# A change to a kernel

A Trainium2 kernel in raw Bass. Each change is traced through the code before it is run; then its result is given, and at the end why.

## The inputs

From the reference program:

~~~python
D_MODEL = 1024
BATCH = 1
SEQ = 512
DEPTH = 2
CTX_LEN = 256
GRID_W = 64
N_BRANCH = 4
BRANCH_W = D_MODEL // N_BRANCH
MLA_HEADS = 4
MLA_NOPE = 64
MLA_ROPE = 32
MLA_V = 64
MLA_Q_LORA = 256
MLA_KV_LORA = 128
ML_HEADS = 4
ML_DH = 64
ML_CONV = 3
ML_CHUNK = 64
GLA_HEADS = 4
GLA_DK = 32
GLA_DV = 64
GLA_RANK = 16
GLA_TAU = 16.0
GLA_CHUNK = 64
DIFF_HEADS = 4
DIFF_DQK = 32
DIFF_DV = 64
ROPE_DIM = 32
ROPE_BASE = 10000.0
Q_BLOCK = 128
N_EXPERTS = 16
EC_CAPACITY = 2
EXPERT_FF = 1408
NEG_BIG = -1e30
EPS = 1e-6
MLA_COLS = (MLA_Q_LORA, MLA_KV_LORA, MLA_ROPE)
ML_COLS = (2 * ML_HEADS * ML_DH, ML_HEADS * ML_DH, ML_HEADS * ML_DH, 2 * ML_HEADS, 2 * ML_HEADS)
GLA_COLS = (GLA_HEADS * GLA_DK, GLA_HEADS * GLA_DK, GLA_HEADS * GLA_DV, GLA_HEADS * GLA_DV, 2 * GLA_RANK)
DIFF_COLS = (DIFF_HEADS * 2 * DIFF_DQK, DIFF_HEADS * 2 * DIFF_DQK, DIFF_HEADS * DIFF_DV)
MIXER_COLS = (sum(MLA_COLS), sum(ML_COLS), sum(GLA_COLS), sum(DIFF_COLS))
N_IN = sum(MIXER_COLS)
~~~

The reference program's inputs, by name, type and shape:

~~~text
x: float32 [1, 512, 1024]
c: float32 [1, 1024]
ctx: float32 [1, 256, 1024]
c_ctx: float32 [1024]
w_ada: float32 [2, 1024, 6144]
b_ada: float32 [2, 6144]
g_mix_pre: float32 [2, 1024]
g_mix_post: float32 [2, 1024]
g_ffn_pre: float32 [2, 1024]
g_ffn_post: float32 [2, 1024]
w_in: float32 [2, 1024, 3024]
g_q_lat: float32 [2, 256]
w_uq: float32 [2, 256, 384]
g_kv_lat: float32 [2, 128]
w_ukv: float32 [2, 128, 512]
w_conv: float32 [2, 3, 512]
b_conv: float32 [2, 512]
b_igate: float32 [2, 2, 4]
b_fgate: float32 [2, 2, 4]
g_mlstm_out: float32 [2, 256]
w_alpha2: float32 [2, 2, 16, 128]
b_alpha: float32 [2, 2, 128]
g_gla_out: float32 [2, 256]
diff_lambda: float32 [2, 4, 32]
g_diff_out: float32 [2, 256]
w_branch: float32 [2, 4, 256, 1024]
w_gate: float32 [2, 1024, 4096]
b_gate: float32 [2, 4096]
w_out: float32 [2, 1024, 1024]
w_router: float32 [2, 1024, 16]
w_e_gate: float32 [2, 16, 1024, 1408]
w_e_up: float32 [2, 16, 1024, 1408]
w_e_down: float32 [2, 16, 1408, 1024]
~~~

## The kernel

This version passes the check below. Parts that the changes do not touch are left out, as marked.

~~~python
import math
from contextlib import ExitStack
import numpy as np
import concourse.bass as bass
from concourse import mybir
F32 = mybir.dt.float32
ALU = mybir.AluOpType
AF = mybir.ActivationFunctionType
AX = mybir.AxisListType
P = 128
D = 1024
KD = D // P
CTX, LAT = 256, 512
T = CTX + LAT
NT = T // P
CT = CTX // P
DEPTH = 2
# ... lines 18 to 20 left out
CAP_L, CAP_C = 2 * LAT // NE, 2 * CTX // NE
# ... lines 22 to 24 left out
SLOTS = 3
SLOT = KD * 512
# ... lines 27 to 65 left out
def constants():
    c = np.zeros((P, CONST_W), np.float32)
    def put(name, a):
# ... lines 69 to 91 left out
        self.eng, self.sems, self.own = eng, sems, own
# ... lines 93 to 102 left out
    def nth(self, name, by=1):
        return self.value(name, by)
# ... lines 105 to 110 left out
def hybrid_layers(nc, I, out, stop=None):
    ctx = ExitStack()
    with ctx:
        def sb(name, cols):
            return ctx.enter_context(nc.sbuf_tensor(name, [P, cols], F32))
# ... lines 116 to 118 left out
        ring = sb("ring", SLOTS * SLOT)
# ... lines 120 to 135 left out
        psum = ctx.enter_context(nc.psum_tensor("psum", [P, 4096], F32))
        banks = [psum[:, i * 512:(i + 1) * 512] for i in range(8)]
        def cc(name):
            s, w = CO[name]
            return const[:, s:s + w]
# ... lines 141 to 143 left out
        ident, ones = cc("ident"), cc("ones")
        names = ["dve_order", "act_order", "pool_order", "a_done", "a_free", "d_done", "d_free", "x_free", "row_free", "pv_done",
                 "g_done", "g_free", "s_done", "s_free", "t_done", "t_free", "wbr0", "wbr1", "x_saved", "x_back", "ml_stored", "ml_bc0", "ml_bc1", "ml_bc2", "ml_bc3",
                 "const_in", "pack_in", "x_in", "w_in0", "w_in1", "w_in2", "w_ht", "w_xn0", "w_xn1", "w_half", "out_done", "x_new", "amod",
                 "silc", "sc_zero", "mod", "mrow", "ssq", "ms", "rt", "xn", "mla_q", "mla_c", "mla_kr", "mla_r", "mla_n", "mla_tm", "mla_kv", "mla_rope",
                 "att_max", "att_p", "att_a", "hs_ms", "hs_rt", "branch_done", "y_ready", "ml_raw", "ml_conv", "ml_qk", "ml_x",
# ... lines 150 to 156 stand in the diff
                l, p = divmod(int(name[3:]), PIECES_ADA)
                return 512, I["w_ada"][l, p]
            if name[:2] == "mg":
# ... lines 160 to 165 left out
            c0 = sum(W_IN_SPLIT[:i])
# ... lines 167 to 179 left out
        SHARED = {0: (0, 0), 5: (0, 1), 1: (1, 0), 6: (1, 1), 2: (2, 0)}
# ... lines 181 to 183 left out
        rings = {"a": [(0, (0, 1, 2, 6, 7))], "d": [(0, (3, 4, 5))], "g": [(0, (6, 7))], "t": [(0, (6, 7))]}
# ... lines 185 to 187 left out
        def score_bank(maps, i):
            if maps == 2:
                return psum[:, 0:2048].rearrange("p (m t) -> p m t", m=2)
            at = (0, 6)[i % 2]
            return psum[:, at * 512:at * 512 + T].unsqueeze(1)
        def segs(L, queries=False):
            return [(CTX, LAT)] if (L == DEPTH - 1 and queries) else [(CTX, LAT), (0, CTX)]
        def qtiles(L):
            return list(range(CT if L == DEPTH - 1 else 0, NT))
        def chunks(L):
            return range(CTX if L == DEPTH - 1 else 0, T, 256)
        def unit(L, u):
# ... lines 200 to 202 left out
            else:
                dt, x = divmod(r, len(chunks(L)))
            return n_, dt, chunks(L)[x]
        def branch_units(L):
            return KD * len(chunks(L))
        def ml_quota(L):
            m = (branch_units(L) - ML_GAP - ML_END) // 4
            assert 4 * m + ML_GAP + ML_END == branch_units(L)
            head = [sum(j == k * NT // m for k in range(m)) for j in range(NT)]
            return head * 4
        MG_ROWS = 6
        def xn_first(L):
# ... lines 215 to 224 stand in the diff
        def df_quota(L):
            q = [1] * 8 + [2] * 11 + [1] * 5 if len(chunks(L)) == 3 else [1] * 10 + [2, 1, 2, 1, 2, 1]
            assert DF_GAP + sum(q) + DF_END + PER_CHUNK == 2 * branch_units(L)
            return q
        def df_chunk(L, i, ago):
            x, r = divmod(i + 1 - ago, PER_CHUNK)
            return x - 1 if r == 0 and 0 < x <= len(chunks(L)) else None
        def ready_at(L, x):
            return sum(len(chunks(l)) for l in range(L)) + x + 1
        def area(start, cols):
            assert start + cols <= WORK_W, (start, cols)
            return work[:, start:start + cols]
        def views(spec):
            at, d = 0, {}
# ... lines 239 to 274 left out
        m_bc = [m_sc, area(RAW + 4 * T + NT * 260, 2 * T), area(RAW + 6 * T + NT * 260, 2 * T), area(RAW + 8 * T + NT * 260, 2 * T)]
        m_bc = [x.rearrange("p (d t) -> p d t", d=2) for x in m_bc]
# ... lines 277 to 294 stand in the diff
        d_y = area(6 * T, NT * 256).rearrange("p (t c) -> p t c", t=NT)
        d_sc = area(8 * T, NT * 256)
# ... lines 297 to 345 left out
        s_ge = small[:, 376:400].rearrange("p (d c) -> p d c", d=2)
# ... lines 347 to 355 left out
        def parts(n, cap):
# ... lines 357 to 363 left out
        def _(pe):
            c = Order(pe, sems, None)
            st = {"a": 0, "d": 0, "g": 0, "s": 0, "t": 0, "unit": 0}
            def job(kind):
                n = st[kind]
                start, of = rings[kind][-1]
                if n - start >= len(of):
                    pe.wait_ge(sems[kind + "_free"], n - len(of) + 1)
                st[kind] = n + 1
                return ring_bank(kind, n)
            def ring(kind, of):
                pe.wait_ge(sems[kind + "_free"], st[kind])
                rings[kind].append((st[kind], of))
            def all_free(kind):
                pe.wait_ge(sems[kind + "_free"], st[kind])
# ... lines 379 to 381 left out
            def stir(kind, n):
                start, of = rings[kind][-1]
                if st[kind] - start >= len(of):
                    pe.wait_ge(sems[kind + "_free"], st[kind] - len(of) + 1)
                stir_bank(ring_bank(kind, st[kind]), n)
# ... lines 387 to 421 left out
            def ada_rows(q):
# ... lines 423 to 426 left out
                for k in range(KD):
                    at = 32 * (k % 4)
# ... lines 429 to 431 left out
            def ada_rows2(q):
                b = job("a")
                for i in range(2):
# ... lines 435 to 437 left out
                    for k in range(KD):
                        at = 32 * (k % 4)
# ... lines 440 to 458 left out
            def merge_units(L, count):
                for _ in range(count):
                    n_, dt, off = unit(L, st["unit"])
                    st["unit"] += 1
                    half, d4 = divmod(dt, 4)
                    n = PIECE[L, f"mg{n_}{half}"]
                    m = 2 * n_ + half
                    if n_ == 3 and dt == 0:
                        pe.wait_ge(sems["df_ready"], ready_at(L, (off - chunks(L)[0]) // 256))
                    if d4 == 0 and off == chunks(L)[0]:
                        if half == 0 and n_ < 3:
                            pe.wait_ge(sems["branch_done"], 4 * L + n_ + 1)
                        weights(n)
                        pe.wait_ge(sems[f"wbr{m % 2}"], 16 * (4 * L + m // 2 + 1))
                    w = slot(n)
                    b = job("g")
                    for k in range(KD):
                        pe.matmul(b[:, 0:256], w[:, k, d4 * P:(d4 + 1) * P], HT[:, k, off:off + 256], start=(k == 0), stop=(k == KD - 1))
                    for i in range(2):
                        ins = pe.matmul(b[:, 256:512], wbr[:, m % 2, i, d4 * P:(d4 + 1) * P], YT[:, n_ % 2, i, off:off + 256],
                                        start=(i == 0), stop=(i == 1))
                    ins.then_inc(sems["g_done"], 1)
                    if d4 == 3 and off == chunks(L)[-1]:
                        used(n, "g")
# ... lines 483 to 518 left out
                        pe.wait_ge(sems["d_free"], marks["turned", off][1])
# ... lines 520 to 543 left out
                    ins.then_inc(sems["d_done"], 1)
# ... lines 545 to 550 left out
                ins.then_inc(sems["d_done"], 1)
# ... lines 552 to 575 left out
            def attention(L, items, maps, q, k, p, PT, v):
                def scores(i, it):
                    n = sum(n for _, n in key_pieces(it[1]))
                    if st["s"] >= groups:
                        pe.wait_ge(sems["s_free"], st["s"] - groups + 1)
                    st["s"] += 1
                    b = score_bank(maps, i)
                    for at in range(0, n, 512):
                        ln = min(n - at, 512)
                        for m in range(maps):
                            ins = pe.matmul(b[:, m, at:at + ln], q(it, m), k(it, m, at, ln), start=True, stop=True)
                    ins.then_inc(sems["s_done"], 1)
                def turn(i, it):
# ... lines 589 to 591 left out
                    keys = range(sum(n for _, n in key_pieces(it[1])) // P)
# ... lines 593 to 595 left out
                def weigh(i, it):
                    pe.wait_ge(sems["d_free"], marks["T", L, maps, it])
                    b = job("d")
                    keys = range(sum(n for _, n in key_pieces(it[1])) // P)
# ... lines 600 to 602 left out
                    ins.then_inc(sems["d_done"], 1)
                pe.wait_ge(sems["s_free"], st["s"])
# ... lines 605 to 629 left out
                pe.wait_ge(sems["s_free"], st["s"])
# ... lines 631 to 634 left out
            def mlstm(L):
# ... lines 636 to 652 left out
                for part, src in enumerate((m_g, m_F)):
                    for d in range(2):
                        for t in range(NT):
                            at = part * 96 + (d * NT + t) * 8
                            ins = pe.transpose(b[:, at:at + 8], src[0:8, d, t * P:(t + 1) * P], ident[0:8, 0:8])
                ins.then_inc(sems["d_done"], 1)
                pe.wait_ge(sems["ml_qk"], c.nth("ml_qk"))
                quota = ml_quota(L)
                def products(h, j):
                    hp = (h % 2) * 64
                    for off, n in (QS if j < CT else QS[:1]):
                        b = job("d")
                        pe.matmul(b[:, 0:n], m_qk[hp:hp + 64, 2 + h // 2, j * P:(j + 1) * P],
                                       m_qk[hp:hp + 64, h // 2, off:off + n], start=True, stop=True).then_inc(sems["d_done"], 1)
                for h in range(4):
                    products(h, 0)
                    for j in range(NT):
# ... lines 670 to 678 left out
                        for d in range(2):
                            ts = ml_tiles(L, d, j)
# ... lines 681 to 689 left out
            def gla(L):
# ... lines 691 to 695 left out
                for off, n in QS:
# ... lines 697 to 700 left out
                weights(n0 + 1)
                w = slot(n0 + 1)
                for t in range(NT):
# ... lines 704 to 753 stand in the diff
                ring("g", (6, 7))
            def diff(L):
# ... lines 756 to 766 left out
                merge_units(L, DF_GAP)
# ... lines 768 to 785 left out
            def merge(L):
# ... lines 787 to 803 left out
                def route(t):
# ... lines 805 to 809 left out
                    if t == QT[-1]:
                        ins.then_inc(sems["d_done"], 1)
# ... lines 812 to 848 left out
            def moe(L):
                pe.wait_ge(sems["aff"], c.nth("aff"))
                for off, n in QS:
# ... lines 852 to 854 left out
                    ins.then_inc(sems["d_done"], 1)
# ... lines 856 to 867 left out
                ins.then_inc(sems["d_done"], 1)
# ... lines 869 to 873 left out
                pe.wait_ge(sems["a_free"], st["a"])
                pe.wait_ge(sems["d_free"], st["d"])
                pe.wait_ge(sems["t_free"], st["t"])
# ... lines 877 to 891 left out
                    pe.wait_ge(sems["rows_in"], c.nth("rows_in", 16))
# ... lines 893 to 896 left out
                    ins.then_inc(sems["rows_t"], 1)
# ... lines 898 to 931 left out
                            ins.then_inc(sems["gu"], 1)
                    def turn_hidden(g):
                        pe.wait_ge(sems["hid"], c.nth("hid"))
# ... lines 935 to 940 left out
                        ins.then_inc(sems["hid_t"], 1)
                    def down(i):
                        if two or i == 2:
                            pe.wait_ge(sems["hid_f"], c.nth("hid_f"))
# ... lines 945 to 963 left out
                        ins.then_inc(sems["ys"], 1)
                    pe.wait_ge(sems["xs"], c.nth("xs"))
# ... lines 966 to 970 left out
                        pe.wait_ge(sems["ys_a"], c.nth("ys_a"))
                        pe.wait_ge(sems["ys_d"], c.nth("ys_d"))
# ... lines 973 to 978 left out
                        pe.wait_ge(sems["sel_c"], c.nth("sel_c"))
# ... lines 980 to 982 left out
                        pe.wait_ge(sems["hid_f"], c.nth("hid_f"))
# ... lines 984 to 989 left out
                        pe.wait_ge(sems["hid_f"], c.nth("hid_f"))
# ... lines 991 to 993 left out
                        pe.wait_ge(sems["ys_a"], c.nth("ys_a"))
                        pe.wait_ge(sems["ys_d"], c.nth("ys_d"))
# ... lines 996 to 1003 left out
                    ins.then_inc(sems["sel_t"], 1)
# ... lines 1005 to 1014 left out
                    ins.then_inc(sems["fsum"], 1)
# ... lines 1016 to 1040 left out
                pe.wait_ge(sems["ys_a"], c.nth("ys_a"))
                pe.wait_ge(sems["ys_d"], c.nth("ys_d"))
# ... lines 1043 to 1046 left out
            for L in range(DEPTH):
                SEG, QS, QT = segs(L), segs(L, True), qtiles(L)
# ... lines 1049 to 1069 left out
                            pe.wait_ge(sems["fsum_free"], c.nth("fsum_free", 2))
# ... lines 1071 to 1078 left out
        def _(act):
            c = Order(act, sems, "act_order")
            st = {"unit": 0}
            def do(*a, **kw):
                c.seq(act.activation(*a, **kw))
            def copy(dst, src):
                c.seq(act.activation(dst, src, AF.Copy))
            def bank():
                return ring_bank("a", c.n["a_done"] - 1)
# ... lines 1088 to 1117 left out
            def gates(L, count):
                for _ in range(count):
                    n_, dt, off = unit(L, st["unit"])
                    st["unit"] += 1
                    n = c.nth("g_done")
                    act.wait_ge(sems["g_done"], n)
                    if n > 2:
                        act.wait_ge(sems["g_free"], n - 2)
                    do(gb[:, n % 2, :], ring_bank("g", n - 1)[:, 0:256], AF.Tanh, scale=0.5, bias=pk("b_gate")[:, n_ * 8 + dt:n_ * 8 + dt + 1])
                    act.sem_inc(sems["gate"], 1)
# ... lines 1128 to 1227 left out
            def softmax(L, items, maps, p, scale):
                for i, it in enumerate(items):
                    if maps == 1 and L == 0 and i >= 3:
                        ada_step(i - 3)
                    if i >= 2:
                        act.wait_ge(sems["d_done"], marks[("T", L, maps, items[i - 2])])
# ... lines 1234 to 1236 left out
                    for m in range(maps):
                        do(p(i % 2, m)[:, 0:n], b[:, m, 0:n], AF.Exp, scale=scale,
                           bias=s_nb[:, i % 2, m:m + 1], accum_out=s_sum[:, i % 2, m:m + 1])
# ... lines 1240 to 1256 left out
            def mlstm(L):
                for i in range(4):
                    for off, n in (QS if i < 2 else SEG):
                        act.wait_ge(sems["a_done"], c.nth("a_done"))
                        b = bank()
                        at = 1 if off == 0 else 259
# ... lines 1263 to 1284 left out
                quota = ml_quota(L)
                for h in range(4):
                    act.wait_ge(sems[f"ml_bc{h}"], c.nth(f"ml_bc{h}", 16))
                    for j in range(NT):
# ... lines 1289 to 1291 left out
                        for d in range(2):
                            for a, z in ml_runs(L, d, j):
                                do(m_W[:, j % 2, d, a:z], m_bc[h][:, d, a:z], AF.Exp, scale=-1.0,
                                   bias=m_gE[:, (d * NT + j) * 8 + 4 * d + h:(d * NT + j) * 8 + 4 * d + h + 1])
# ... lines 1296 to 1300 left out
            def gla(L):
# ... lines 1302 to 1312 left out
                for off, n in SEG:
                    act.wait_ge(sems["a_done"], c.nth("a_done"))
                    b = bank()
                    copy(g_k[:, off:off + n], b[:, 0:n])
                    act.sem_inc(sems["a_free"], 1)
                for t in range(NT):
                    act.wait_ge(sems["a_done"], c.nth("a_done"))
                    b = bank()
                    copy(g_v[:, t, :], b[:, 0:256])
                    if t in QT:
                        do(YT[:, 0, t // 3, (t % 3) * 256:(t % 3) * 256 + 256], b[:, 256:512], AF.Silu)
                    act.sem_inc(sems["a_free"], 1)
                for d in range(2):
                    for off, n in SEG:
                        act.wait_ge(sems["a_done"], c.nth("a_done"))
                        b = bank()
# ... lines 1329 to 1350 stand in the diff
                do(s_lam[:, 2:4], s_lam[:, 0:2], AF.Exp)
                act.sem_inc(sems["lam_e"], 1)
# ... lines 1353 to 1363 left out
                gates(L, DF_GAP)
# ... lines 1365 to 1414 left out
            def moe(L):
# ... lines 1416 to 1424 left out
                def hidden(g):
                    act.wait_ge(sems["gu"], c.nth("gu"))
# ... lines 1427 to 1432 left out
                    act.sem_inc(sems["silu"], 1)
                    c.nth("gu")
                def turned(g):
                    act.wait_ge(sems["hid_t"], c.nth("hid_t"))
                    n = min(4, NF - 4 * g)
                    copy(e_hidT[:, 4 * g:4 * g + n, 0:cap], banks[(4, 5, 4)[g]][:, 0:n * cap].rearrange("p (f j) -> p f j", f=n))
                    act.sem_inc(sems["hid_f"], 1)
                def expert(last):
# ... lines 1441 to 1451 left out
                    act.wait_ge(sems["ys"], c.nth("ys", 3))
                    do(e_ys[0:CAP_L, 0:512], banks[6][0:CAP_L, :], AF.Copy, scale=s_sel[0:CAP_L, 1, 0:1])
                    for q in range(2 if cap != 64 else 0):
                        do(e_ys[CAP_L:CAPS, 256 * q:256 * q + 256], banks[4][32 * q:32 * q + CAP_C, 0:256], AF.Copy,
                           scale=s_sel[32 * q:32 * q + CAP_C, 1, 1:2])
                    act.sem_inc(sems["ys_a"], 1)
                act.sem_inc(sems["ys_a"], 1)
# ... lines 1459 to 1467 left out
                for x in range(n + 2 * more):
                    if x < n:
                        t = order[x]
                        if x < 2:
                            act.wait_ge(sems["fsum"], c.nth("fsum"))
# ... lines 1473 to 1492 left out
            for L in range(DEPTH):
                SEG, QS, QT = segs(L), segs(L, True), qtiles(L)
# ... lines 1495 to 1518 left out
        def _(dve):
# ... lines 1520 to 1522 left out
            def bank():
                return ring_bank("d", c.n["d_done"] - 1)
            def tt(o_, a, b, op):
                S(dve.tensor_tensor(o_, a, b, op))
            def ts(o_, a, s1, op0, s2=None, op1=None):
                if op1 is None:
                    S(dve.tensor_scalar(o_, a, s1, None, op0))
                else:
                    S(dve.tensor_scalar(o_, a, s1, s2, op0, op1))
            def copy(o_, a):
                S(dve.tensor_copy(o_, a))
            def stt(o_, a, s, b, op0, op1):
                S(dve.scalar_tensor_tensor(out=o_, in0=a, scalar=s, in1=b, op0=op0, op1=op1))
            def scan(o_, a, b, init, op0, op1):
                S(dve.tensor_tensor_scan(o_, a, b, init, op0, op1))
# ... lines 1538 to 1574 left out
                    dve.sem_inc(sems["fsum_free"], 1)
                tt(o_x[:, t, :], o_x[:, t, :], y[:, t, :], ALU.add)
                dve.sem_inc(sems["x_new"], 1)
            def merged(L, count):
                for _ in range(count):
                    n_, dt, off = unit(L, st["unit"])
                    st["unit"] += 1
                    n = c.nth("gate")
                    dve.wait_ge(sems["gate"], n)
                    m = mT[:, dt, off:off + 256]
                    stt(m if n_ == 0 else pb, gb[:, n % 2, :], 1.0, ring_bank("g", n - 1)[:, 256:512], ALU.add, ALU.mult)
                    dve.sem_inc(sems["g_free"], 1)
                    if n_ > 0:
                        tt(m, m, pb, ALU.add)
# ... lines 1589 to 1643 left out
                        dve.wait_ge(sems["d_done"], c.nth("d_done"))
                        b = bank()
                        copy(PT(i % 2)[:, at:at + ln], b[:, 0:ln])
                        dve.sem_inc(sems["d_free"], 1)
                def result(i, it):
                    dve.wait_ge(sems["d_done"], c.nth("d_done"))
# ... lines 1650 to 1652 left out
                    dve.sem_inc(sems["d_free"], 1)
# ... lines 1654 to 1710 left out
                    dve.wait_ge(sems["d_done"], c.nth("d_done"))
                    b = bank()
                    ts(YT[:, br % 2, i, chunks(L)[x]:chunks(L)[x] + 256], b[:, 0:256], gain[:, i:i + 1], ALU.mult, 0.5 * factor, ALU.mult)
                    dve.sem_inc(sems["d_free"], 1)
                dve.sem_inc(sems["df_ready"], 1)
            def finish(L, br, y, gain, factor=1.0, units=0):
                dve.sem_inc(sems["y_ready"], 1)
                merged(L, units)
                for i in range(2):
                    for off, n in QS:
                        dve.wait_ge(sems["d_done"], c.nth("d_done"))
# ... lines 1722 to 1727 left out
                        dve.sem_inc(sems["d_free"], 1)
                dve.sem_inc(sems["branch_done"], 1)
            def mla(L):
                dve.wait_ge(sems["mla_r"], c.nth("mla_r"))
                S(dve.reciprocal(s_lat[:, 0, QT[0]:NT], s_lat[:, 0, QT[0]:NT]))
                def queries(t):
                    dve.wait_ge(sems["d_done"], c.nth("d_done"))
                    b = bank()
                    ts(a_qtm[:, t, :, :], b[:, 0:384].rearrange("p (h c) -> p h c", h=4), s_lat[:, 0, t:t + 1], ALU.mult)
                    dve.sem_inc(sems["d_free"], 1)
                    if t >= CT:
                        rope(a_qtm[:, t, :, 64:96], t, 4, a_tmp)
                first = [t for t in QT if t >= CT]
# ... lines 1741 to 1744 left out
                dve.wait_ge(sems["d_done"], c.nth("d_done"))
                b = bank()
                copy(a_kr, b[:, 0:NT * 32].rearrange("p (t c) -> p t c", t=NT))
                dve.sem_inc(sems["d_free"], 1)
# ... lines 1749 to 1762 left out
            def mlstm(L):
# ... lines 1764 to 1768 left out
                for i in range(4):
                    for off, n in (QS if i < 2 else SEG):
                        at = 0 if off == 0 else 258
# ... lines 1772 to 1783 left out
                for d in range(2):
# ... lines 1785 to 1789 left out
                    def last():
# ... lines 1791 to 1801 left out
                dve.wait_ge(sems["d_done"], c.nth("d_done"))
                b = bank()
                copy(m_gE, b[:, 0:192])
                dve.sem_inc(sems["d_free"], 1)
                dve.sem_inc(sems["ml_e"], 1)
                merged(L, ML_GAP - ML_EARLY)
                quota = ml_quota(L)
                for h in range(4):
                    for j in range(NT):
                        qk = {}
                        for off, n in (QS if j < CT else QS[:1]):
                            dve.wait_ge(sems["d_done"], c.nth("d_done"))
# ... lines 1814 to 1823 left out
                        for _ in qk:
                            dve.sem_inc(sems["d_free"], 1)
# ... lines 1826 to 1830 left out
                    for d in range(2):
# ... lines 1832 to 1837 left out
                        rb = m_den[:, 1, 0:nq].unsqueeze(2).to_broadcast([P, nq, 64])
# ... lines 1839 to 1846 left out
                merged(L, quota[-1])
                head_norm(m_y, m_sc)
                gated(m_y, 1)
                finish(L, 1, m_y, pk("g_ml"), 1.0, ML_END)
            def gated(y, br):
# ... lines 1852 to 1919 stand in the diff
                            copy(g_y[:, t, :], b[:, 0:256])
# ... lines 1921 to 1926 stand in the diff
            def diff(L):
                lam0 = 0.8 - 0.6 * math.exp(-0.3 * L)
                lv = pk("lam")
                for i in range(2):
                    tt(s_l[:, 32 * i:32 * i + 32], lv[:, 64 * i:64 * i + 32], lv[:, 64 * i + 32:64 * i + 64], ALU.mult)
                    S(dve.tensor_reduce(s_lam[:, i:i + 1], s_l[:, 32 * i:32 * i + 32], AX.X, ALU.add))
                dve.sem_inc(sems["lam_p"], 1)
                dve.wait_ge(sems["lam_e"], c.nth("lam_e"))
                stt(s_lam[:, 4:5], s_lam[:, 2:3], lam0, s_lam[:, 3:4], ALU.add, ALU.subtract)
                ts(s_lam[:, 5:6], s_lam[:, 4:5], -1.0, ALU.mult)
# ... lines 1937 to 1949 left out
                last = len(chunks(L)) - 1
# ... lines 1951 to 1954 left out
            def merge(L):
# ... lines 1956 to 1959 left out
                dve.wait_ge(sems["grow"], c.nth("grow", len(QS)))
# ... lines 1961 to 1970 left out
            def route(L):
                t0, nq = QT[0], len(QT)
                dve.wait_ge(sems["d_done"], c.nth("d_done"))
# ... lines 1974 to 1978 left out
                dve.sem_inc(sems["d_free"], 1)
# ... lines 1980 to 1985 left out
                for off, n in QS:
                    dve.wait_ge(sems["d_done"], c.nth("d_done"))
                    b = bank()
                    copy(e_affT[0:NE, off:off + n], b[0:NE, 0:n])
                    dve.sem_inc(sems["d_free"], 1)
# ... lines 1991 to 2010 left out
                dve.wait_ge(sems["d_done"], c.nth("d_done"))
                b = bank()
                copy(e_pos[:, t0:NT, :], b[:, t0 * NE:NT * NE].rearrange("p (t e) -> p t e", t=nq))
                dve.sem_inc(sems["d_free"], 1)
            def moe(L):
# ... lines 2016 to 2042 left out
                def tokens():
                    dve.wait_ge(sems["rows_t"], c.nth("rows_t"))
                    for off, n in QS:
                        j, at, cp = (0, 0, CAP_L) if off else (1, CAP_L, CAP_C)
# ... lines 2047 to 2052 left out
                    dve.sem_inc(sems["xs"], 1)
                def hidden(g):
                    dve.wait_ge(sems["silu"], c.nth("silu"))
                    dve.wait_ge(sems["gu"], c.nth("gu", 2))
# ... lines 2057 to 2061 left out
                        dve.sem_inc(sems["hid_f"], 1)
# ... lines 2063 to 2066 left out
                        dve.sem_inc(sems["hid"], 1)
# ... lines 2068 to 2074 left out
                        dve.wait_ge(sems["sel_t"], c.nth("sel_t"))
                        copy(selT[0:CAP_L, :, :], banks[5][0:CAP_L, 0:2 * P].rearrange("p (x c) -> p x c", x=2))
                        dve.sem_inc(sems["sel_c"], 1)
                    dve.wait_ge(sems["put"], c.nth("put"))
# ... lines 2079 to 2085 left out
                    dve.wait_ge(sems["ys"], c.nth("ys", 3))
# ... lines 2087 to 2090 left out
                    dve.sem_inc(sems["ys_d"], 1)
# ... lines 2092 to 2102 left out
                dve.sem_inc(sems["ys_d"], 1)
# ... lines 2104 to 2130 left out
            for L in range(DEPTH):
                SEG, QS, QT = segs(L), segs(L, True), qtiles(L)
# ... lines 2133 to 2141 left out
                            dve.wait_ge(sems["d_done"], c.nth("d_done"))
# ... lines 2143 to 2145 left out
                            dve.sem_inc(sems["d_free"], 1)
# ... lines 2147 to 2172 left out
                                            bass.IndirectOffsetOnAxis(idx[0:cap, 0:1], 0)).then_inc(sems["rows_in"], 16)
                def scatter():
                    pool.wait_ge(sems["idx_now"], c.nth("idx_now"))
                    pool.wait_ge(sems["ys_a"], c.nth("ys_a"))
                    pool.wait_ge(sems["ys_d"], c.nth("ys_d"))
                    pool.nop(nofuse=True)
                    pool.indirect_dma_start(f_rows[L][:, :], bass.IndirectOffsetOnAxis(idx[0:cap, 1:2], 0), e_ys[0:cap, :], None,
                                            compute_op=ALU.add).then_inc(sems["scat"], 16)
                    pool.wait_ge(sems["scat"], c.nth("scat", 16))
                    pool.sem_inc(sems["put"], 1)
                if L == 0:
                    pool.sem_inc(sems["put"], 1)
# ... lines 2185 to 2191 left out
                    pool.wait_ge(sems["rows_t"], c.nth("rows_t"))
# ... lines 2193 to 2241 left out
                eng.wait_ge(sems["ys"], (L + 1) * NE * 3 - (SLOTS - 1 - i))
# ... lines 2243 to 2304 left out
                        sp.wait_ge(sems["gu"], (e - ago) * 6 + (L * NE * 6 + used_by + 1))
                    else:
                        sp.wait_ge(sems["ys"], (e - ago) * 3 + (L * NE * 3 + used_by - 6 + 1))
# ... lines 2308 to 2312 left out
                        sp.wait_ge(sems["gu"], e * 6 + (L * NE * 6 + i + 1))
                    else:
                        sp.wait_ge(sems["ys"], e * 3 + (L * NE * 3 + i - 6 + 1))
# ... lines 2316 to 2318 left out
                        sp.wait_ge(sems["rows_in"], 16)
# ... lines 2320 to 2347 left out
    first = CT if L == DEPTH - 1 else 0
    if d == 0:
        ts = range(j, NT)
    elif j < CT:
        ts = list(range(0, j + 1)) + list(range(CT, NT))
    else:
        ts = range(CT, j + 1)
# ... lines 2355 to 2367 left out
def gla_chunk(d, i):
    nc_ = CTX // 64
    if d == 0:
        return i
    return nc_ - 1 - i if i < nc_ else T // 64 - 1 - (i - nc_)
# ... lines 2373 to 2400 left out
    L = w.shape[0]
# ... lines 2402 to 2414 left out
    L, E, d, f = w.shape
# ... lines 2416 to 2418 left out
    L, E, f, d = w.shape
# ... lines 2420 to 2424 left out
    I = {k: np.ascontiguousarray(v) for k, v in inputs.items()}
# ... lines 2426 to 2443 left out
~~~

## The check

Each version is built for the chip and then run in the instruction-level simulator with its race detector on. The run must end, and the outputs must be finite and agree with the reference within bounds. A version can fail by a data race, a semaphore race, a deadlock, NaN or inf, wrong values, a read of memory that it has not written, or a refusal by the build. The simulator fills memory that was never written with NaN and refuses most reads of bytes that still belong to an earlier tile.

## Change 1, to the kernel above

~~~diff
--- before.py
+++ after.py
@@ -150,7 +150,7 @@
                  "ml_l", "ml_m", "ml_e", "ml_rows", "ml_w", "ml_mask", "ml_s", "gl_in", "gl_x", "gl_l", "gl_g", "gl_e",
                  "gl_ops", "gl_att", "gl_state", "lam_p", "lam_e", "gate", "mg_sum", "yo", "diag", "grow",
                  "rt_max", "rt_exp", "aff", "pos", "sel", "chosen", "idx_next", "idx_now", "xn_stored", "zeros", "zeroed",
-                 "rows_in", "rows_t", "xs", "gu", "silu", "hid", "hid_t", "hid_f", "ys", "ys_a", "ys_d", "scat", "put", "sel_t", "sel_c", "fsum", "fsum_free", "df_ready"] + [f"f_back{t}" for t in range(NT)]
+                 "rows_in", "rows_t", "xs", "gu", "silu", "hid", "hid_t", "hid_f", "ys", "ys_a", "ys_d", "scat", "put", "sel_t", "sel_c", "fsum", "fsum_free", "df_ready", "gl_sc"] + [f"f_back{t}" for t in range(NT)]
         sems = {n: ctx.enter_context(nc.semaphore(n)) for n in names}
         def source(L, name):
             if name[:3] == "ada":
@@ -215,10 +215,15 @@
             return 1 + sum(len(qtiles(l)) + NT for l in range(L))
         ML_GAP, ML_EARLY, ML_END, GL_END, DF_GAP, DF_END = 5, 2, 3, 2, 2, 3
         def gl_quota(L):
-            q = [(6, 2, (1, 0, 1, 0, 1, 1)), (4, 2, (1, 0, 1, 0, 1, 1))] if len(chunks(L)) == 3 else \
-                [(5, 1, (1, 0, 1, 0)), (3, 1, (1, 0, 1, 0))]
-            assert sum(a + b + sum(x) for a, b, x in q) + GL_END == branch_units(L)
+            q = (5, 3, ((2, 1, 1, 1, 1, 1), (2, 1, 1, 1, 1, 1))) if len(chunks(L)) == 3 else (4, 3, ((1, 1, 1, 1), (1, 1, 1, 0)))
+            assert q[0] + q[1] + sum(sum(x) for x in q[2]) + GL_END == branch_units(L)
             return q
+        def gl_ahead(L):
+            if len(qtiles(L)) == 6:
+                return (0, 0, 0, 0), (0, 0, 0, 0), (1, 0, 0, 0), (0, 0, 2, 4), (0, 4, 6, 8), (0, 8, 10, 11)
+            return (0, 0, 0, 0), (1, 0, 0, 0), (0, 0, 3, 6), (0, 6, 9, 11)
+        def gl_masked(L, d, i):
+            return 2 * sum(len(qtiles(l)) for l in range(L)) + d * len(qtiles(L)) + i + 1
         PER_CHUNK = 8
         def df_items(L):
             return [(h, t) for t in qtiles(L) for h in range(4)]
@@ -277,18 +282,17 @@
         gI, gF = area(13504, T), area(13504 + T, T)
         g_q, g_k = area(0, T), area(T, T)
         g_lg = area(2 * T, 2 * T).rearrange("p (d t) -> p d t", d=2)
-        g_t1, g_t2 = area(4 * T, T), area(5 * T, T)
-        g_a = area(6 * T, 2 * T).rearrange("p (d t) -> p d t", d=2)
-        g_qd = area(6 * T, T)
-        g_ki = area(7 * T, T)
-        g_qm = area(8 * T, 4 * T).rearrange("p (h t) -> p h t", h=4)
-        g_ke = area(12 * T, T)
+        g_t1 = area(4 * T, T)
+        g_ki = area(5 * T, T), area(6 * T, T)
+        g_ke = area(7 * T, T)
+        g_a = area(10 * T, 2 * T).rearrange("p (d t) -> p d t", d=2)
         g_v = area(13 * T, NT * 256).rearrange("p (t c) -> p t c", t=NT)
-        g_S = area(15 * T, 12 * 256).rearrange("p (c n) -> p c n", c=12)
+        g_S = [area(at * T, 12 * 256).rearrange("p (c n) -> p c n", c=12) for at in (15, 8)]
         g_y = area(19 * T, NT * 256).rearrange("p (t c) -> p t c", t=NT)
-        g_A = (area(21 * T, 512), g_t1[:, 0:512])
+        g_A = area(21 * T, 512), area(12 * T, 512)
         g_sl = area(21 * T + 512, 256)
         g_sc = area(15 * T, NT * 256)
+        g_scores = psum[:, 0:2048].rearrange("p (h c) -> p h c", h=4)
         d_q = area(17 * T, 2 * T).rearrange("p (i t) -> p i t", i=2)
         d_k = area(2 * T, 2 * T).rearrange("p (i t) -> p i t", i=2)
         d_v = area(4 * T, NT * 256).rearrange("p (t h c) -> p t h c", t=NT, h=4)
@@ -704,50 +708,76 @@
                     tm(w, 0, 512 if t in QT else 256, t)
                 used(n0 + 1)
                 all_free("a")
-                quota = gl_quota(L)
+                at_start, at_states, at_step = gl_quota(L)
                 wa = pk("w_alpha").rearrange("p (d n) -> p d n", d=2)
                 for d in range(2):
                     for off, n in SEG:
                         b = job("a")
                         pe.matmul(b[:, 0:n], wa[0:16, d, :], g_a[0:16, d, off:off + n], start=True, stop=True).then_inc(sems["a_done"], 1)
                 all_free("a")
-                ring("g", (6, 7, 0, 1, 2))
-                for d in range(2):
-                    at_start, at_states, at_step = quota[d]
-                    merge_units(L, at_start)
+                ring("d", (2, 3, 4, 5))
+                ring("g", (6, 7, 0, 1))
+                merge_units(L, at_start)
+                opened = st["g"]
+                pe.wait_ge(sems["g_free"], opened - 2)
+                rings["g"].append((opened, (6, 7)))
+                def turn_keys():
                     pe.wait_ge(sems["gl_ops"], c.nth("gl_ops"))
                     for off, n in SEG:
                         transpose_tiles("d", lambda t: g_t1[:, t * P:(t + 1) * P], seg_tiles(off, n))
-                    pe.wait_ge(sems["d_free"], st["d"])
-                    for i in range(11):
+                def states(d, first, last):
+                    if last and not first:
+                        pe.wait_ge(sems["d_free"], st["d"])
+                    for i in range(first, last):
                         ch = gla_chunk(d, i)
                         t, r = ch // 2, (ch % 2) * 64
                         b = job("d")
                         pe.matmul(b[:, 0:256], g_ke[r:r + 64, t * P:(t + 1) * P], g_v[r:r + 64, t, :],
-                                       start=True, stop=True).then_inc(sems["d_done"], 1)
-                        if i == 5:
-                            merge_units(L, at_states // 2)
-                    merge_units(L, at_states - at_states // 2)
-                    stir("g", 8)
+                                  start=True, stop=True).then_inc(sems["d_done"], 1)
+                def scores(d, first):
+                    for i in range(first, first + 2):
+                        t = QT[i]
+                        at = (i % 2) * P
+                        for h in range(4):
+                            r = slice(32 * h, 32 * h + 32)
+                            ins = pe.matmul(g_scores[:, h, at:at + P], g_ki[d][r, t * P:(t + 1) * P], g_lg[r, d, t * P:(t + 1) * P],
+                                            start=True, stop=True)
+                        ins.then_inc(sems["gl_sc"], 1)
+                def step(d, i):
+                    t = QT[i]
+                    pe.wait_ge(sems["gl_att"], gl_masked(L, d, i))
+                    b = job("d")
+                    for r in range(2):
+                        pe.matmul(b[r * 64:r * 64 + 64, 0:256], g_lg[:, d, t * P + r * 64:t * P + r * 64 + 64],
+                                  g_S[d][:, 2 * t + r, :], start=True, stop=False, skip_group_check=True)
+                    for h in range(4):
+                        ins = pe.matmul(b[:, h * 64:h * 64 + 64], g_A[i % 2][:, h * P:(h + 1) * P],
+                                        g_v[:, t, h * 64:h * 64 + 64], start=False, stop=True, skip_group_check=True)
+                    ins.then_inc(sems["d_done"], 1)
+                turn_keys()
+                for x in range(at_states):
+                    states(0, 4 * x, min(4 * x + 4, 11))
+                    merge_units(L, 1)
+                pe.wait_ge(sems["gl_ops"], c.nth("gl_ops"))
+                pe.wait_ge(sems["g_free"], opened)
+                ring("d", (4, 5))
+                scores(0, 0)
+                for d in range(2):
+                    if d == 1:
+                        pe.wait_ge(sems["gl_ops"], c.nth("gl_ops"))
+                        scores(1, 0)
                     pe.wait_ge(sems["gl_state"], c.nth("gl_state"))
-                    def scores(t):
-                        b = job("d")
-                        pe.matmul(b[:, :].rearrange("p (h c) -> p h c", h=4), g_ki[:, t * P:(t + 1) * P],
-                                       g_qm[:, :, t * P:(t + 1) * P], start=True, stop=True).then_inc(sems["d_done"], 1)
-                    scores(QT[0])
-                    for i, t in enumerate(QT):
-                        if i + 1 < len(QT):
-                            scores(QT[i + 1])
-                        merge_units(L, at_step[i])
-                        pe.wait_ge(sems["gl_att"], c.nth("gl_att"))
-                        b = job("d")
-                        for r in range(2):
-                            pe.matmul(b[r * 64:r * 64 + 64, 0:256], g_qd[:, t * P + r * 64:t * P + r * 64 + 64],
-                                      g_S[:, 2 * t + r, :], start=True, stop=False, skip_group_check=True)
-                        for h in range(4):
-                            ins = pe.matmul(b[:, h * 64:h * 64 + 64], g_A[i % 2][:, h * P:(h + 1) * P],
-                                            g_v[:, t, h * 64:h * 64 + 64], start=False, stop=True, skip_group_check=True)
-                        ins.then_inc(sems["d_done"], 1)
+                    for i in range(len(QT)):
+                        turn, a, b, z = gl_ahead(L)[i] if d == 0 else (0, 0, 0, 0)
+                        states(1, a, b)
+                        merge_units(L, at_step[d][i])
+                        states(1, b, z)
+                        if i % 2 == 0 and i + 2 < len(QT):
+                            pe.wait_ge(sems["gl_att"], gl_masked(L, d, i + 1))
+                            scores(d, i + 2)
+                        step(d, i)
+                        if turn:
+                            turn_keys()
                 merge_units(L, GL_END)
                 stir("g", 6)
                 finish_transposes(g_y)
@@ -1329,22 +1359,28 @@
                         do(g_lg[:, d, off:off + n], b[:, 0:n], AF.Identity, bias=pk("b_alpha")[:, d:d + 1])
                         act.sem_inc(sems["a_free"], 1)
                 act.sem_inc(sems["gl_in"], 1)
+                parts = (g_t1, g_ki[1])
                 for d in range(2):
-                    do((g_t1, g_t2)[d], g_lg[:, d, :], AF.Abs)
-                    do((g_t1, g_t2)[d], (g_t1, g_t2)[d], AF.Exp, scale=-1.0)
-                    do((g_t1, g_t2)[d], (g_t1, g_t2)[d], AF.Ln, bias=ones[:, 0:1])
-                act.sem_inc(sems["gl_l"], 1)
-                quota = gl_quota(L)
+                    do(parts[d], g_lg[:, d, :], AF.Abs)
                 for d in range(2):
-                    gates(L, 2 * (d == 0))
+                    do(parts[d], parts[d], AF.Exp, scale=-1.0)
+                for d in range(2):
+                    do(parts[d], parts[d], AF.Ln, bias=ones[:, 0:1])
+                    act.sem_inc(sems["gl_l"], 1)
+                at_start, at_states, at_step = gl_quota(L)
+                def decays(d):
                     act.wait_ge(sems["gl_g"], c.nth("gl_g"))
-                    do(g_t1, g_t1, AF.Exp)
-                    do(g_t2, g_lg[:, d, :], AF.Exp, scale=-1.0)
-                    do(g_lg[:, d, :], g_lg[:, d, :], AF.Exp)
-                    do(s_ge[:, d, :], s_ge[:, d, :], AF.Exp)
+                    do(g_t1, g_t1, AF.Exp, scale=1.0 / 16)
                     act.sem_inc(sems["gl_e"], 1)
-                    at_start, at_states, at_step = quota[d]
-                    gates(L, at_start - 2 * (d == 0) + at_states + sum(at_step))
+                    do(g_lg[:, d, :], g_ki[d], AF.Exp, scale=1.0 / 16)
+                    do(g_ki[d], g_ki[d], AF.Exp, scale=-1.0 / 16)
+                    do(s_ge[:, d, :], s_ge[:, d, :], AF.Exp, scale=1.0 / 16)
+                    act.sem_inc(sems["gl_e"], 1)
+                gates(L, 2)
+                decays(0)
+                gates(L, at_start - 2 + at_states + at_step[0][0])
+                decays(1)
+                gates(L, sum(at_step[0][1:]) + sum(at_step[1]))
                 finish(L, GL_END)
             def diff(L):
                 act.wait_ge(sems["lam_p"], c.nth("lam_p"))
@@ -1852,68 +1888,75 @@
                 for t in QT:
                     tt(y[:, t, :], y[:, t, :], YT[:, br % 2, t // 3, (t % 3) * 256:(t % 3) * 256 + 256], ALU.mult)
             def gla(L):
-                quota = gl_quota(L)
-                S(dve.memset(g_qm, 0.0))
-                dve.wait_ge(sems["gl_in"], c.nth("gl_in"))
-                dve.wait_ge(sems["gl_l"], c.nth("gl_l"))
-                for d in range(2):
+                at_start, at_states, at_step = gl_quota(L)
+                q0 = QS[-1][0]
+                heads = cc("heads").unsqueeze(2).to_broadcast([P, 4, 64])
+                def sums(d):
+                    dve.wait_ge(sems["gl_l"], c.nth("gl_l"))
                     x = g_lg[:, d, :]
-                    ts(x, x, 0.0, ALU.min)
-                    tt(x, x, (g_t1, g_t2)[d], ALU.subtract)
-                    ts(x, x, 1.0 / 16, ALU.mult)
-                merged(L, 2)
-                for d in range(2):
-                    x = g_lg[:, d, :]
-                    xs_ = x if d == 0 else x[:, ::-1]
-                    o_ = g_t2 if d == 0 else g_t2[:, ::-1]
-                    scan(o_, cc("resets"), xs_, 0.0, ALU.mult, ALU.add)
-                    copy(x, g_t2)
-                    xc = x.rearrange("p (c l) -> p c l", l=64)
-                    end = xc[:, :, 63] if d == 0 else xc[:, :, 0]
-                    copy(s_ge[:, d, :], end)
-                    t1 = g_t1.rearrange("p (c l) -> p c l", l=64)
-                    tt(t1, s_ge[:, d, :].unsqueeze(2).to_broadcast([P, 12, 64]), xc, ALU.subtract)
+                    stt(x, x, 0.0, (g_t1, g_ki[1])[d], ALU.min, ALU.subtract)
+                    scan(g_ki[d] if d == 0 else g_ki[d][:, ::-1], cc("resets"), x if d == 0 else x[:, ::-1], 0.0, ALU.mult, ALU.add)
+                    xc = g_ki[d].rearrange("p (c l) -> p c l", l=64)
+                    copy(s_ge[:, d, :], xc[:, :, 63] if d == 0 else xc[:, :, 0])
+                    tt(g_t1.rearrange("p (c l) -> p c l", l=64), s_ge[:, d, :].unsqueeze(2).to_broadcast([P, 12, 64]), xc, ALU.subtract)
                     dve.sem_inc(sems["gl_g"], 1)
-                    at_start, at_states, at_step = quota[d]
+                def keys():
                     dve.wait_ge(sems["gl_e"], c.nth("gl_e"))
-                    q0 = QS[-1][0]
                     tt(g_t1, g_t1, g_k, ALU.mult)
-                    tt(g_ki, g_t2, g_k, ALU.mult)
-                    stt(g_qd[:, q0:T], g_q[:, q0:T], 32 ** -0.5, g_lg[:, d, q0:T], ALU.mult, ALU.mult)
-                    for h in range(4):
-                        copy(g_qm[32 * h:32 * h + 32, h, q0:T], g_qd[32 * h:32 * h + 32, q0:T])
                     dve.sem_inc(sems["gl_ops"], 1)
+                def operands(d):
+                    dve.wait_ge(sems["gl_e"], c.nth("gl_e"))
+                    tt(g_ki[d], g_ki[d], g_k, ALU.mult)
+                    stt(g_lg[:, d, q0:T], g_q[:, q0:T], 32 ** -0.5, g_lg[:, d, q0:T], ALU.mult, ALU.mult)
+                    dve.sem_inc(sems["gl_ops"], 1)
+                def turned_keys():
                     for off, n in SEG:
                         dve.wait_ge(sems["d_done"], c.nth("d_done"))
                         b = bank()
                         copy(g_ke[:, off:off + n], b[:, 0:n])
                         dve.sem_inc(sems["d_free"], 1)
-                    merged(L, at_start - 2 * (d == 0))
-                    heads = cc("heads").unsqueeze(2).to_broadcast([P, 4, 64])
-                    S(dve.memset(g_S[:, gla_chunk(d, 0), :], 0.0))
-                    for i in range(11):
+                def states(d, first, last):
+                    if last and not first:
+                        S(dve.memset(g_S[d][:, gla_chunk(d, 0), :], 0.0))
+                    for i in range(first, last):
                         a, z = gla_chunk(d, i), gla_chunk(d, i + 1)
                         dve.wait_ge(sems["d_done"], c.nth("d_done"))
                         b = bank()
                         tt(g_sl.rearrange("p (h c) -> p h c", h=4), b[:, 0:256].rearrange("p (h c) -> p h c", h=4), heads, ALU.mult)
                         dve.sem_inc(sems["d_free"], 1)
-                        stt(g_S[:, z, :], g_S[:, a, :], s_ge[:, d, a:a + 1], g_sl, ALU.mult, ALU.add)
-                        if i == 7:
-                            merged(L, at_states // 2)
-                    dve.sem_inc(sems["gl_state"], 1)
-                    merged(L, at_states - at_states // 2)
+                        stt(g_S[d][:, z, :], g_S[d][:, a, :], s_ge[:, d, a:a + 1], g_sl, ALU.mult, ALU.add)
+                    if last == 11 and first < last:
+                        dve.sem_inc(sems["gl_state"], 1)
+                def masked(d, i):
                     mask = cc(("m_fwd", "m_bwd")[d]).unsqueeze(1).to_broadcast([P, 4, P])
-                    def masked(i):
-                        dve.wait_ge(sems["d_done"], c.nth("d_done"))
-                        b = bank()
-                        tt(g_A[i % 2].rearrange("p (h c) -> p h c", h=4), b[:, :].rearrange("p (h c) -> p h c", h=4), mask, ALU.mult)
-                        dve.sem_inc(sems["d_free"], 1)
-                        dve.sem_inc(sems["gl_att"], 1)
-                    masked(0)
+                    at = (i % 2) * P
+                    dve.wait_ge(sems["gl_sc"], c.nth("gl_sc"))
+                    tt(g_A[i % 2].rearrange("p (h c) -> p h c", h=4), g_scores[:, :, at:at + P], mask, ALU.mult)
+                    dve.sem_inc(sems["gl_att"], 1)
+                dve.wait_ge(sems["gl_in"], c.nth("gl_in"))
+                sums(0)
+                merged(L, 2)
+                keys()
+                operands(0)
+                merged(L, 1)
+                turned_keys()
+                merged(L, at_start - 3)
+                for x in range(at_states):
+                    states(0, 4 * x, min(4 * x + 4, 11))
+                    if x:
+                        merged(L, 1)
+                masked(0, 0)
+                masked(0, 1)
+                merged(L, 1)
+                for d in range(2):
+                    if d == 1:
+                        masked(1, 0)
+                        masked(1, 1)
                     for i, t in enumerate(QT):
-                        if i + 1 < len(QT):
-                            masked(i + 1)
-                        merged(L, at_step[i])
+                        turn, a, b, z = gl_ahead(L)[i] if d == 0 else (0, 0, 0, 0)
+                        states(1, a, b)
+                        merged(L, at_step[d][i])
+                        states(1, b, z)
                         dve.wait_ge(sems["d_done"], c.nth("d_done"))
                         b = bank()
                         if d == 0:
@@ -1921,6 +1964,16 @@
                         else:
                             tt(g_y[:, t, :], b[:, 0:256], g_y[:, t, :], ALU.add)
                         dve.sem_inc(sems["d_free"], 1)
+                        if i + 2 < len(QT):
+                            masked(d, i + 2)
+                        if d == 0:
+                            if i == 0:
+                                sums(1)
+                            if i == 1:
+                                keys()
+                                operands(1)
+                            if turn:
+                                turned_keys()
                 head_norm(g_y, g_sc)
                 gated(g_y, 2)
                 finish(L, 2, g_y, pk("g_gla"), 1.0, GL_END)
~~~

### Trace

1. Diff, hunk by hunk.
 - Names: adds semaphore `gl_sc`.
 - Quotas: new `gl_quota`, plus `gl_ahead` (per-step slices of direction 1's states) and `gl_masked` (absolute `gl_att` targets).
 - Views: `g_t1` at 4T, `g_ki` pair at 5T and 6T, `g_ke` at 7T, `g_a` at 10T, `g_S` pair at 15T and 8T, `g_A` at 21T and 12T. `g_scores` is PSUM columns 0:2048, banks 0 to 3, one per head.
 - PE: the "d" ring becomes (2,3,4,5) and later (4,5). The "g" ring becomes (6,7,0,1) and later (6,7). Scores become four K=32 products.
 - ACT: `parts`, two `gl_l` increments, `decays` with two `gl_e` increments per direction.
 - DVE: `sums`, `keys`, `operands`, `turned_keys`, `states`, `masked`, interleaved by `gl_ahead`.

2. Unit counts. For L=0: 5+3+7+7+2 = 24 = 8·3. For L=1: 4+3+4+3+2 = 16 = 8·2. Both asserts hold. ACT for L=0 runs 2, then 5-2+3+2 = 8, then 5+7 = 12, which is 22 plus `GL_END`. The count matches.

3. SBUF layout, T=768. `g_S[1]` is 12·256 = 3072 = 4T, so 8T to 12T. It covers `g_a` (10T to 12T). Could `g_a` still be read? Its readers are the alpha products, completed before `all_free("a")`, while the memset of `g_S[1]` comes in direction 0's later steps. `g_A[1]` is 12T to 12T+512, below `g_v` at 13T. `g_S[0]` ends at 19T where `g_y` starts. `g_sl` starts where `g_A[0]` ends. No live overlap.

4. Is `g_ki[1]` both a Ln scratch and a scan result? `stt(x, x, 0.0, (g_t1, g_ki[1])[d], ...)` consumes the scratch before `scan(g_ki[d]...)` writes it, and `sums(1)` waits for the second `gl_l`. `sums(1)` also rewrites `g_t1`; direction 0's transposes of it ended before DVE's `turned_keys` passed `d_done`. Closed.

5. Deadlock, L=0. DVE runs `merged(L, 2)`, keys, operands, `merged(L, 1)`, so `g_free` reaches s+3, where s is the first "g" job. PE's `pe.wait_ge(sems["g_free"], opened - 2)` needs s+5-2 = s+3, then issues the transposes that DVE's `turned_keys` awaits. `gl_ops` has four increments (keys 0, operands 0, keys 1, operands 1) against four PE waits in that order. ACT's `decays(1)` follows unit 10; DVE runs `sums(1)` after step 0, and step 1's unit 11 comes after `decays(1)`. The state slices 0-2, 2-4 | 4-6, 6-8 | 8-10, 10-11 run in the same order on PE and DVE. For L=1 the slices are 0-3, 3-6 | 6-9, 9-11. Each `gl_state` increment occurs once. No cycle.

6. Bank handover in the "g" ring. With at_start 5, jobs s to s+4 on (6,7,0,1) take five turns over four banks, so two of them share a bank. The appended ring `(opened, (6, 7))` makes `job` skip its wait for two jobs, and only s+3 is known free. If indexing is relative to the ring start, job s+4 and job `opened` both use bank 6; PE reaches the latter after `states(0, 0, 4)`, none of which needs DVE to have finished `merged(L, at_start - 3)`. If indexing is by n modulo the length, the next banks can differ. The body of `ring_bank` is left out, so this stays a suspicion and carries no verdict.

7. Scores operands. Rows `slice(32 * h, 32 * h + 32)` start at 0/32/64/96, which the Trainium skill's tensor-engine page allows as row tiles. Different row tiles of one tiling mode must not write one bank and quadrant at once; head h always writes bank h, so that rule is kept. `start=True` clears bits, not data, so tile i+1 in columns 128:256 leaves tile i's numbers intact.

8. Entry to banks 0 to 3. `pe.wait_ge(sems["g_free"], opened)` clears 0 and 1; `ring("d", (4, 5))` waits for all "d" jobs, clearing 2 and 3. Closed.

9. Who reads banks 0 to 3 while PE writes them? PE in `scores(0, 0)`:
 - i=0: four products to `g_scores[:, h, 0:128]`, then `ins.then_inc(sems["gl_sc"], 1)`.
 - i=1: four products to `g_scores[:, h, 128:256]`, in the same banks, then a second increment.
 DVE's `masked(0, 0)` does `dve.wait_ge(sems["gl_sc"], c.nth("gl_sc"))`, whose value at the first call is 1. It then reads `g_scores[:, :, 0:128]`: banks 0 to 3 on all 128 partitions. Nothing between PE's two groups waits for DVE, and DVE's value 1 does not cover the second group. The columns are disjoint but bank and quadrant are the same.

10. Does disjointness of columns save it? The Trainium skill's PSUM page says a TensorE write and a VectorE read in the same bank × quadrant collide even at other addresses, raising an error and giving wrong data. So an order is needed, and none is found for this pair.

11. Other pairs. A middle one, `scores(0, 2)`: DVE reaches `masked(0, 2)` only after `d_done` of `step(0, 0)`, which PE issues after both groups; the same page says matmuls complete in program order. Before writing, PE waits `gl_masked(L, d, 1)`, so the previous reads are over. That pair is ordered both ways, as is `scores(0, 4)`. The pair opening direction 1 is not: DVE consumes the last step of direction 0, then `masked(1, 0)` waits only for the first increment of `scores(1, 0)`, while PE goes straight on to the second group. DVE can be already waiting there, so the overlap is realistic. It recurs in L=1.

12. `g_A` reuse: `masked(d, i + 2)` follows the result of `step(d, i)`, and `masked(1, 0)` follows the last steps of direction 0. Closed.

13. Weighing: the arithmetic, memory layout and semaphore counts hold. The certain lack of order is between PE's second score group and DVE's first masked read, in banks 0 to 3, at the start of each direction. The ring handover of step 6 may be an earlier fault of the same class. The forecast is a data race reported as a PSUM bank conflict.

Verdict before the run: it fails with a data race (chance of passing: 17 in 100).

### Result

The version failed with a data race.

~~~text
PsumBankConflict: PSUM bank conflict (core 0): PE WRITE(psum) and the earlier Activation READ(psum) both use PSUM bank 6, partitions 0-31, and nothing orders them: the earlier instruction is Activation instruction #254 and engine PE is only synchronized with Activation instructions through #252.
Prior Instruction I-15511 : ACT Activation wait:S[g_free]>=27 out=[dt.float32@YT_set+5376:[[6144, 128], [1, 256]]] in=[dt.float32@psum_set+3072:[[4096, 128], [1, 256]], dt.float32@pack_set+89:[[1933, 128], [1, 1]], 0.5, 0] func=ActivationFunctionType.Tanh  update:S[act_order]++1
Current Instruction I-1808 :  PE Matmult out=[dt.float32@psum_set+3072:[[4096, 128], [1, 256]]] in=[dt.float32@HT_set+512:[[6144, 128], [1, 256]], dt.float32@ring_set+128:[[12288, 128], [1, 128]]] start_tensor_calc=True stop_tensor_calc=False tile_size=(128, 128) tile_position=(0, 0) 
~~~

## Trying a fix

Step 6's suspicion is the fault: Activation #254 waits `g_free` 27, so it reads job 28, s+4 with s=24, in bank 6. The PE write is `opened`, job 29; `opened - 2` releases only 27. A wait for `opened` must follow `turn_keys()`. Step 9's score pairs need one increment each.

~~~diff
--- before.py
+++ after.py
@@ -743,5 +743,5 @@
                             ins = pe.matmul(g_scores[:, h, at:at + P], g_ki[d][r, t * P:(t + 1) * P], g_lg[r, d, t * P:(t + 1) * P],
                                             start=True, stop=True)
-                        ins.then_inc(sems["gl_sc"], 1)
+                    ins.then_inc(sems["gl_sc"], 1)
                 def step(d, i):
                     t = QT[i]
@@ -758,7 +758,8 @@
                 for x in range(at_states):
                     states(0, 4 * x, min(4 * x + 4, 11))
+                    if x == 0:
+                        pe.wait_ge(sems["g_free"], opened)
                     merge_units(L, 1)
                 pe.wait_ge(sems["gl_ops"], c.nth("gl_ops"))
-                pe.wait_ge(sems["g_free"], opened)
                 ring("d", (4, 5))
                 scores(0, 0)
@@ -1931,5 +1932,6 @@
                     mask = cc(("m_fwd", "m_bwd")[d]).unsqueeze(1).to_broadcast([P, 4, P])
                     at = (i % 2) * P
-                    dve.wait_ge(sems["gl_sc"], c.nth("gl_sc"))
+                    if i % 2 == 0:
+                        dve.wait_ge(sems["gl_sc"], c.nth("gl_sc"))
                     tt(g_A[i % 2].rearrange("p (h c) -> p h c", h=4), g_scores[:, :, at:at + P], mask, ALU.mult)
                     dve.sem_inc(sems["gl_att"], 1)
~~~

DVE frees s+3 and s+4 after `turned_keys()` and before its first `states`, so the moved wait closes bank 6 without a cycle; it still precedes `scores(0, 0)` and clears banks 0 and 1. Six or four query tiles give three or two `gl_sc` increments per direction, matched by the even calls of `masked`. The main risk is a later fault of the change, perhaps in left-out code that now inherits the two-bank "d" ring. Chance of passing: 77 in 100.

The patched version passed the check.

The run confirms both mends together: the moved `opened` wait orders bank 6, and one `gl_sc` increment per pair orders the score banks; neither was tested alone, and the patched version was not run on a chip. With jobs counted from 0, the value 27 that `opened - 2` waits for covers jobs up to 26, not job 27. It cures the fault. It gives up DVE masking tile 0 while PE writes tile 1, which the bank rule forbids. In layer 1 the moved wait also adds order that four jobs on four banks do not need there.

## Why change 1 failed

The rule is that two engines must be ordered on one PSUM bank and quadrant, whatever the columns; it comes from the message and from the Trainium skill's PSUM page. Before the change, the five-bank ring kept the wait in `job`, and `def ring` waits for every job before a new ring starts. For the score groups the old code had one product and one `d_done` per tile, each tile in its own bank of the "d" ring. On a chip an overlap would raise PSUM_COLLISION, and job 28's values could be overwritten before they are used: harm (not run).

The trace in hindsight. The outcome was reached by another pair: step 13 rested on PE's second score group against DVE's `masked` read, while the first fault reported lay in the "g" ring. Step 6 had that mechanism, recounted true, and stopped at the left-out `ring_bank`. The message's bank settles the doubt: indexing is from the ring's start. Counting by n modulo the length would have put job 29 on bank 7, last used by job 25, which the wait covers.

The score-group fault of step 9 stands in the printed lines. The simulator stopped before it in the failing version, and the patched version mends it together with the ring, so no run showed it alone. Steps 9 to 11 hold as a reading of the code.

To carry over. When a PSUM bank ring is shortened by hand without its full wait, count which job last used each kept bank and compare that with the semaphore value waited for, since restarting the ring's count also drops the per-job wait for the first turn over the kept banks.
